# A change to a kernel

A Trainium2 kernel in Tile. Each change is traced through the code before it is run; then its result is given, and at the end why.

## The inputs

From the reference program:

~~~python
D_MODEL = 1024
BATCH = 1
SEQ = 128
DEPTH = 1
DEC_BATCH = 1
DEC_SEQ = 1024
PAST_LEN = 128
GRID_W = 64
RWKV_WIDTH = D_MODEL // 2
HEAD_SIZE = 64
RWKV_HEADS = RWKV_WIDTH // HEAD_SIZE
CONV_WIDTH = D_MODEL - RWKV_WIDTH
CONV_GROUPS = 8
DECAY_LORA = 64
AAA_LORA = 64
GATE_LORA = 128
D_FF = 4 * D_MODEL
RWKV_SPLITS = (RWKV_WIDTH, RWKV_WIDTH, RWKV_WIDTH, DECAY_LORA, DECAY_LORA, AAA_LORA, AAA_LORA, GATE_LORA)
RWKV_OFFSETS = [int(o) for o in np.cumsum(RWKV_SPLITS)[:-1]]
RWKV_COLS = int(sum(RWKV_SPLITS))
IN_COLS = RWKV_COLS + 3 * CONV_WIDTH
NORM_EPS = 1e-6
GN_EPS = HEAD_SIZE * 1e-5
kernel_name = "hybrid_rwkv7_shortconv_diffusion_step"
_first_inputs = setup_inputs
_narrow_inputs = setup_inputs
~~~

The reference program's inputs, by name, type and shape:

~~~text
x_prompt: float32 [1, 128, 1024]
x_sample: float32 [1, 1024, 1024]
c: float32 [1, 1024]
state_rwkv_fwd: float32 [1, 1, 8, 64, 64]
state_rwkv_bwd: float32 [1, 1, 8, 64, 64]
c_ctx: float32 [1024]
w_mod: float32 [1, 1024, 6144]
b_mod: float32 [1, 6144]
norm1_g: float32 [1, 1024]
w_in: float32 [1, 1024, 3456]
mu_shift: float32 [1, 1920]
w0_f: float32 [1, 512]
w_w2_f: float32 [1, 64, 512]
w0_b: float32 [1, 512]
w_w2_b: float32 [1, 64, 512]
a0_f: float32 [1, 512]
w_a2_f: float32 [1, 64, 512]
a0_b: float32 [1, 512]
w_a2_b: float32 [1, 64, 512]
w_g2: float32 [1, 128, 512]
k_k: float32 [1, 512]
k_a: float32 [1, 512]
r_k: float32 [1, 8, 64]
ln_x_w: float32 [1, 512]
ln_x_b: float32 [1, 512]
conv_w: float32 [1, 3, 512]
conv_gain: float32 [1, 512]
w_out: float32 [1, 1024, 1024]
norm2_g: float32 [1, 1024]
w_ff1: float32 [1, 1024, 4096]
w_ff2: float32 [1, 4096, 1024]
final_g: float32 [1024]
~~~

## The kernel

This version passes the check below. Parts that the changes do not touch are left out, as marked.

~~~python
from contextlib import ExitStack
import concourse.bass as bass
import concourse.tile as tile
from concourse import mybir
from concourse._compat import with_exitstack
F32 = mybir.dt.float32
F32R = mybir.dt.float32r
F16 = mybir.dt.float16
AF = mybir.ActivationFunctionType
ALU = mybir.AluOpType
PSUM = bass.MemoryType.PSUM
DRAM = bass.MemoryType.DRAM
D = 1024
KD = D // 128
NT = 1152
TT = NT // 128
C = 64
NCH = NT // C
DFF = 4096
KAPPA = 0.6065306597126334
NN = 3
NW = NT // NN
class Order:
    HOP = {("pe", "dve"): 205.0, ("pe", "act"): 205.0, ("dve", "pe"): 170.0, ("act", "pe"): 185.0,
           ("act", "dve"): 150.0, ("dve", "act"): 130.0, ("act", "pool"): 170.0, ("pool", "dve"): 80.0,
           ("dve", "pool"): 150.0, ("pool", "act"): 110.0, ("pool", "pe"): 150.0}
    SLACK = 60.0
    LOAD = 1290.0
    TICK, COLUMNS = 10240.0 / 3, 3000.0
    class Task:
        def __init__(self, od, prio, gen, need=1):
            self.gen, self.prio, self.need = gen, prio, need
            self.ops, self.cond, self.ready, self.eager = [], None, None, False
            self.at = 0.0
            od.count += 1
            self.n = od.count
    def __init__(self):
        self.free = {"pe": 0.0, "dve": 0.0, "act": 0.0, "pool": 0.0, "dma": 0.0}
        self.log = {}
        self.columns = {}
        self.table = None
        self.sub = 0.0
        self.cur = None
        self.count = 0
        self.tasks = []
        self.banks, self.refs, self.held = {}, {}, set()
    @staticmethod
    def box(ap):
        st = ap.ap[0][0]
        p0, f0 = (ap.offset // st, ap.offset % st) if st else (0, ap.offset)
        f1 = f0 + sum((n - 1) * s for s, n in ap.ap[1:]) + 1
        return ap.tensor.name, p0, p0 + ap.ap[0][1], f0, f1
    def room(self, ap):
        b = self.box(ap)
        return (b[0], 0, 128, 0, 1 << 20) if b[0] in self.banks else b
    def start(self, eng, bi, bo, pe=None):
        t = 0.0
        if pe:
            t = self.sub + pe[1] * (1 if self.warm(self.sub) else 2)
        for wr, bs in ((False, bi), (True, bo)):
            for nm, p0, p1, f0, f1 in bs:
                for q0, q1, g0, g1, te_, en, w in self.log.get(nm, ()):
                    if (wr or w or nm in self.banks) and p0 < q1 and q0 < p1 and f0 < g1 and g0 < f1 and en != eng:
                        t = max(t, te_ + self.HOP.get((en, eng), 70.0))
        return t
    def emit(self, opts, outs, ins, fn, tail=0.0, pe=None, table=None):
        op = (opts, [self.room(a) for a in outs], [self.room(a) for a in ins], fn, tail, pe, table,
              self.cur is not None and self.cur.eager)
        if self.cur is None:
            return self.issue(op, self.choose(op)[1])
        for b in op[1] + op[2]:
            if b[0] in self.refs:
                self.refs[b[0]] += 1
        self.cur.ops.append(op)
    def post(self, fn):
        if self.cur is None:
            fn()
        else:
            self.cur.ops.append((None, (), (), fn, 0.0, None, None, False))
    def choose(self, op, at=0.0):
        best = None
        for eng, dur in op[0]:
            t = max(self.free[eng], self.start(eng, op[2], op[1], op[5]), at)
            u = max(t, self.free[eng] + self.switch(op))
            if best is None or u + dur < best[2]:
                best = (t if op[7] else u, eng, u + dur)
        return best
    def switch(self, op):
        return self.LOAD if op[6] and op[6] != self.table else 0.0
    def warm(self, t):
        return self.columns.get(int(t / self.TICK) - 1, 0.0) >= self.COLUMNS
    def behind(self, target, grace):
        k = int(self.now / self.TICK)
        return self.columns.get(k, 0.0) < target * (self.now / self.TICK - k) - grace
    def idle(self):
        return not any(t.ops for t in self.tasks)
    def issue(self, op, eng, at=0.0):
        opts, bo, bi, fn, tail, pe, table, _ = op
        t = max(self.free[eng] + self.switch(op), self.start(eng, bi, bo, pe), at)
        self.table = table or self.table
        d = dict(opts)[eng]
        if pe:
            k = int(t / self.TICK)
            if not self.warm(t):
                d *= 2
            self.columns[k] = self.columns.get(k, 0.0) + pe[0]
            self.sub = t + d * (0.5 if pe[2] else 0.0)
        e = self.free[eng] = t + d
        for w, bs in ((False, bi), (True, bo)):
            for nm, p0, p1, f0, f1 in bs:
                l = self.log.setdefault(nm, [])
                l.append((p0, p1, f0, f1, e + tail, eng, w))
                if len(l) > 40:
                    del l[0]
        return fn(eng)
    def last(self, name):
        l = self.log.get(name)
        return max(e[4] for e in l) if l else 0.0
    def free_banks(self):
        return [n for n, r in self.refs.items() if not r and n not in self.held]
    def bank(self):
        fr = self.free_banks()
        assert fr, "no bank left"
        n = min(fr, key=self.last)
        if self.cur is not None:
            self.fresh.append(n)
            self.held.add(n)
        return self.banks[n]
    def wait(self, t):
        self.cur.at = max(self.cur.at, t)
    def spawn(self, *a):
        self.tasks.append(Order.Task(self, *a))
    def advance(self, t):
        self.cur, self.fresh = t, []
        try:
            t.cond = next(t.gen)
        except StopIteration:
            t.gen = None
        self.cur = None
        for n in self.fresh:
            self.held.discard(n)
        t.ready = None
    def run(self, tasks):
        for t in tasks:
            self.spawn(*t)
        self.now = 0.0
        while self.tasks:
            moved = True
            while moved:
                moved = False
                for t in sorted(self.tasks, key=lambda t: (t.prio, t.n)):
                    while True:
                        while t.ops and t.ops[0][0] is None:
                            t.ops.pop(0)[3]()
                            moved = True
                        if t.ops or t.gen is None:
                            break
                        if t.cond is not None and not t.cond():
                            break
                        if len(self.free_banks()) < t.need:
                            break
                        self.advance(t)
                        moved = True
                self.tasks = [t for t in self.tasks if t.ops or t.gen is not None]
            best = None
            for t in self.tasks:
                if not t.ops:
                    continue
                if t.ready is None:
                    t.ready = self.choose(t.ops[0], t.at)
                s, eng, _ = t.ready
                if s < self.free[eng]:
                    t.ready = self.choose(t.ops[0], t.at)
            cand = [t for t in self.tasks if t.ops]
            if not cand:
                assert not self.tasks, "no task can go on"
                break
            f = min(cand, key=lambda t: (t.ready[0], t.prio, t.n))
            s0, eng = f.ready[0], f.ready[1]
            t = min((t for t in cand if t.ready[1] == eng and t.ready[0] <= s0 + self.SLACK),
                    key=lambda t: (t.prio, t.ready[0], t.n))
            r = self.choose(t.ops[0], t.at)
            if r != t.ready:
                t.ready = r
                if r[1] != eng or r[0] > s0 + self.SLACK:
                    continue
            op = t.ops.pop(0)
            for b in op[1] + op[2]:
                if b[0] in self.refs:
                    self.refs[b[0]] -= 1
            self.now = r[0]
            self.issue(op, r[1], t.at)
            t.ready, t.at = None, t.at if t.ops else 0.0
# ... lines 194 to 201 left out
):
    nc = tc.nc
    te, ve, se, ge, sy = nc.tensor, nc.vector, nc.scalar, nc.gpsimd, nc.sync
    od = Order()
    def size(ap):
        n = 1
        for _, c in ap.ap[1:]:
            n *= c
        return n
    def in_psum(ap):
        return ap.space == PSUM
    def aps(*xs):
        return [x for x in xs if isinstance(x, bass.AP)]
    def act(out, in_, func=AF.Copy, **kw):
        x = aps(kw.get("scale"), kw.get("bias"))
        d = (52 if in_psum(in_) else 94) + 47 * len(x) + size(in_) / 1.2
        od.emit([("act", d)], [out] + aps(kw.get("accum_out")), [in_] + x,
                lambda e: se.activation(out=out, in_=in_, func=func, **kw),
                table={AF.Ln: "ln", AF.Exp: "exp", AF.Tanh: "exp"}.get(func))
    def engines(eng, d):
        return [(e, d[e]) for e in ((eng,) if isinstance(eng, str) else eng)]
    ENG = {"dve": ve, "act": se, "pool": ge}
    def tt(out, a, b, op, eng="dve"):
        n = size(out)
        eng = ("dve", "pool") if eng == "any" else eng
        od.emit(engines(eng, {"dve": 69 + n * 1.04, "pool": 150 + n * 2.1}), [out], [a, b],
                lambda e: ENG[e].tensor_tensor(out=out, in0=a, in1=b, op=op))
    def tsc(out, a, s1, op0, s2=None, op1=None, eng="dve"):
        n, x = size(out), aps(s1, s2)
        d = {"dve": 69 + 61 * len(x) + n * (1.04 if in_psum(a) or in_psum(out) else 0.52),
             "pool": 260 + n * 3.4}
        def fn(e):
            if op1 is None:
                return ENG[e].tensor_scalar(out=out, in0=a, scalar1=s1, scalar2=None, op0=op0)
            return ENG[e].tensor_scalar(out=out, in0=a, scalar1=s1, scalar2=s2, op0=op0, op1=op1)
        od.emit(engines(eng, d), [out], [a] + x, fn)
    def stt(out, a, s, b, op0, op1):
        od.emit([("dve", 69 + size(out) * 1.04 + 61 * len(aps(s)))], [out], [a, b] + aps(s),
                lambda e: ve.scalar_tensor_tensor(out=out, in0=a, scalar=s, in1=b, op0=op0, op1=op1))
    def cp(out, in_, eng=("dve", "act")):
        n = size(out)
        d = {"dve": 69 + n * (1.04 if in_psum(in_) else 0.52), "act": (52 if in_psum(in_) else 94) + n / 1.2,
             "pool": 150 + n * 2.1}
        od.emit(engines(eng, d), [out], [in_],
                lambda e: se.activation(out=out, in_=in_, func=AF.Copy) if e == "act"
                else ENG[e].tensor_copy(out=out, in_=in_))
    def mul(out, in_, s):
        n = size(out)
        d = {"dve": 130 + n * (1.04 if in_psum(in_) else 0.52), "act": (99 if in_psum(in_) else 141) + n / 1.2}
        od.emit(engines(("dve", "act"), d), [out], [in_, s],
                lambda e: se.activation(out=out, in_=in_, func=AF.Copy, scale=s) if e == "act"
                else ve.tensor_scalar(out=out, in0=in_, scalar1=s, scalar2=None, op0=ALU.mult))
    def lin(out, in_, s, b, eng=("dve", "act")):
        n = size(out)
        d = {"dve": 191 + n * (1.04 if in_psum(in_) else 0.52), "act": (146 if in_psum(in_) else 188) + n / 1.2}
        od.emit(engines(eng, d), [out], [in_, s, b],
                lambda e: se.activation(out=out, in_=in_, func=AF.Identity, scale=s, bias=b) if e == "act"
                else ve.tensor_scalar(out=out, in0=in_, scalar1=s, scalar2=b, op0=ALU.mult, op1=ALU.add))
    def scan(out, a, b):
        od.emit([("dve", 80 + size(out) * 1.04)], [out], [a, b],
                lambda e: ve.tensor_tensor_scan(out=out, data0=a, data1=b, initial=0.0, op0=ALU.mult, op1=ALU.add))
    def fill(out, v):
        od.emit([("pool", 80 + size(out) * 0.9)], [out], [], lambda e: ge.memset(out, v))
    def pe_op(out, lhsT, rhs, fn):
        n, m = size(rhs), size(lhsT)
        f32 = lhsT.dtype == F32
        ldw = (m / 1.2 if lhsT.dtype != F16 else 20.0) + 5.0
        part = n * (2 if f32 else 1) / 2.4
        d = (part + max(part, ldw) if f32 else max(part, 26.0)) + 2.0
        if f32 and m == 64:
            d = max(80.0, 0.75 * d)
        elif f32 and m == 32:
            d /= 4
        cols = n * m * lhsT.ap[0][1] / 16384.0 * (4 if f32 else 1)
        od.emit([("pe", d)], [out], [lhsT, rhs], fn, 0.0, (cols, ldw, f32))
    def mm(out, lhsT, rhs, start=True, stop=True, **kw):
        pe_op(out, lhsT, rhs, lambda e: te.matmul(out, lhsT=lhsT, rhs=rhs, start=start, stop=stop, **kw))
    def tr(out, in_, identity):
        pe_op(out, in_, identity, lambda e: te.transpose(out=out, in_=in_, identity=identity))
    def dma(out, in_):
        n = size(out) * 4 * out.ap[0][1]
        od.emit([("dma", max(480.0, n / 350.0))], [out], [in_], lambda e: sy.dma_start(out=out, in_=in_), 1900.0)
    def split(src, hi, lo, eng="dve"):
        cp(hi, src)
        tt(lo, src, hi.bitcast(F32), ALU.subtract, eng)
    const = ctx.enter_context(tc.tile_pool(name="const", bufs=1))
    l_pool = ctx.enter_context(ExitStack())
    lp = l_pool.enter_context(tc.tile_pool(name="lora", bufs=1, side="right"))
    dram = ctx.enter_context(tc.tile_pool(name="dram", bufs=1, space=DRAM))
    p1 = ctx.enter_context(tc.tile_pool(name="p1", bufs=1))
    raws = [p1.tile([128, KD, 128], F32, name=f"raw{i}") for i in range(2)]
    w2s = [p1.tile([128, 2, KD, 128], F32R, name=f"w2_{i}") for i in range(2)]
    h_pool = ctx.enter_context(ExitStack())
    hT = h_pool.enter_context(tc.tile_pool(name="hT", bufs=1)).tile([128, 2, KD, NT], F32R, name="hT")
    q_pool = ctx.enter_context(ExitStack())
    hp = q_pool.enter_context(tc.tile_pool(name="hp", bufs=1))
    bon_d = dram.tile([4, 128, NT], F32, name="bon_d")
    qr_d = dram.tile([4, 2, 128, NCH, 2 * C], F32, name="qr_d")
    kb_d = dram.tile([4, 2, 128, NCH, 2 * C], F32, name="kb_d")
    v_d = dram.tile([4, 128, NCH, C], F32, name="v_d")
    o_d = dram.tile([8, 128, NT], F32, name="o_d")
    x1_d = dram.tile([TT, 128, D], F32, name="x1_d")
    gate_d = dram.tile([2, 2, D], F32, name="gate_d")
    def x_rows(i):
        return x_prompt[0] if i == 0 else x_sample[0, (i - 1) * 128:i * 128, :]
    def y_rows(i):
        return y_prompt[0] if i == 0 else y_sample[0, (i - 1) * 128:i * 128, :]
    HALF = ((0, slice(0, 64)), (1, slice(64, 128)))
    psum = ctx.enter_context(ExitStack())
    banks = psum.enter_context(tc.tile_pool(name="banks", bufs=1, space=PSUM))
    psum.enter_context(tc.manual_schedule())
    bank_t = [banks.tile([128, 512], F32, name=f"bank{i}") for i in range(8)]
    for b in bank_t:
        nm = od.box(b)[0]
        od.banks[nm], od.refs[nm] = b, 0
    def ps_get(shape, dt=F32):
        b = od.bank()
        n = 1
        for x in shape[1:]:
            n *= x
        v = (b if dt == F32 else b.bitcast(dt))[:, 0:n]
        if len(shape) == 3:
            v = v.rearrange("p (a b) -> p a b", b=shape[2])
        elif len(shape) == 4:
            v = v.rearrange("p (a b c) -> p a b c", b=shape[2], c=shape[3])
        return v
    def flag(f, *a):
        od.post(lambda: f(*a))
    def mark(d, key, v=True):
        od.post(lambda: d.__setitem__(key, v))
    def count(d, key=0):
        od.post(lambda: d.__setitem__(key, (d.get(key, 0) if isinstance(d, dict) else d[key]) + 1))
    def hold(ps):
        b = od.box(ps)[0]
        od.fresh.remove(b)
        return b
    def free(b):
        flag(od.held.discard, b)
    def part(state, end):
        while not end():
            if state[1] is not None:
                yield lambda: end() or state[1]()
                if not state[1]():
                    return
            try:
                state[1] = next(state[0])
            except StopIteration:
                return
            yield
    ident = const.tile([128, 128], F32, name="ident")
    ge.memset(ident, 1.0)
    ge.affine_select(out=ident, in_=ident, pattern=[[-1, 128]], compare_op=ALU.is_equal,
                     fill=0.0, base=0, channel_multiplier=1)
    sc_t = const.tile([128, KD, 32], F32, name="sc")
    fill(sc_t, 0.0)
    sc = sc_t[:, :, 0:2]
    sel = const.tile([128, 2], F32, name="sel")
    ge.tensor_tensor(out=sel, in0=ident[:, 0:2], in1=ident[:, 32:34], op=ALU.add)
    for i in (64, 96):
        ge.tensor_tensor(out=sel, in0=sel, in1=ident[:, i:i + 2], op=ALU.add)
    eps = const.tile([128, 3], F32, name="eps")
# ... lines 363 to 365 left out
    ident16 = const.tile([128, 128], F16, name="ident16")
    nident16 = const.tile([128, 128], F16, name="nident16")
    eye16 = lp.tile([128, C], F16, name="eye16")
    ones_blk = hp.tile([128, 128], F32, name="ones_blk")
    mean_blk = lp.tile([128, 128], F32, name="mean_blk")
    ones_full = const.tile([128, 128], F32, name="ones_full")
    scan_m = hp.tile([128, 6, C + 1], F32, name="scan_m")
    wmask = lp.tile([128, 2, 128], F32, name="wmask")
    lmask = lp.tile([128, 2, 6, C], F16, name="lmask")
    def aff(t, pattern, op, v, base, cm):
        od.emit([("pool", 200 + size(t) * 2.1)], [t], [t],
                lambda e: ge.affine_select(out=t, in_=t, pattern=pattern, compare_op=op, fill=v, base=base,
                                           channel_multiplier=cm))
    def mask_task():
        fill(ones_blk, 0.0)
        fill(ones_blk[0:64, 0:64], 1.0)
        fill(ones_blk[64:128, 64:128], 1.0)
        fill(scan_m, 1.0)
        fill(scan_m[:, :, 0:1], 0.0)
        cp(ident16, ident, ("pool",))
        tsc(nident16, ident, -1.0, ALU.mult, eng="pool")
        for h, p in HALF:
            cp(eye16[p], ident[p, p], ("pool",))
        tsc(mean_blk, ones_blk, 1.0 / 64, ALU.mult, eng="pool")
        fill(ones_full, 1.0)
        fill(wmask, 1.0)
        fill(lmask, 0.0)
        yield
        for h, p in HALF:
            for d in range(2):
                sg = 1 if d == 0 else -1
                aff(wmask[p, d, 0:64], [[sg, 64]], ALU.is_gt, 0.0, 0, -sg)
                aff(wmask[p, d, 64:128], [[sg, 64]], ALU.is_ge, 0.0, 0, -sg)
                for l in range(6):
                    k = 1 << l
                    n, m = C // (2 * k), lmask[p, d, l, :]
                    v = m.rearrange("p (n two k) -> p n two k", two=2, k=k)[:, :, d, :]
                    off = k if d == 0 else 0
                    fill(v, -1.0)
                    aff(v, [[-2 * k, n], [0, k]], ALU.is_ge, 0.0, -off, 1)
                    aff(v, [[2 * k, n], [0, k]], ALU.is_ge, 0.0, off + k - 1, -1)
                    aff(m, [[-1, 64]], ALU.not_equal, 1.0, 0, 1)
                    yield
    prm = const.tile([128, 160], F32, name="prm")
    rows = {}
    groups = [[("c", c_lat, 8), ("cctx", c_ctx.unsqueeze(0), 8), ("n1", norm1_g, 8), ("bm", b_mod, 48)],
              [("mu", mu_shift, 15), ("w0_f", w0_f, 4), ("w0_b", w0_b, 4), ("a0_f", a0_f, 4),
               ("a0_b", a0_b, 4), ("kk", k_k, 4), ("ka", k_a, 4), ("lnw", ln_x_w, 4), ("lnb", ln_x_b, 4),
               ("gain", conv_gain, 4), ("n2", norm2_g, 8), ("rk", r_k, 4), ("cw", conv_w, 12)]]
    n0 = 0
    for grp in groups:
        for nm, ap, n in grp:
            rows[nm] = n0
            n0 += n
    def par(nm, i):
        return prm[:, rows[nm] + i:rows[nm] + i + 1]
    der = const.tile([128, 72], F32, name="der")
    modc = const.tile([128, 48, 2], F32, name="modc")
    s1 = const.tile([128, KD, 2], F32, name="s1")
    s2 = const.tile([128, KD, 2], F32, name="s2")
    lw_w = hp.tile([128, 512], F32, name="lw_w")
    lw_a = hp.tile([128, 512], F32, name="lw_a")
    lw_g = lp.tile([128, 512], F32, name="lw_g")
    zin = lp.tile([128, 4, 2, C], F32, name="zin")
    th_w = hp.tile([128, NT], F32, name="th_w")
    al_s = hp.tile([128, NT], F32, name="al_s")
    sg_s = lp.tile([128, NT], F32, name="sg_s")
    def dcol(i):
        return der[:, i:i + 1]
# ... lines 435 to 437 left out
    for i in range(4):
        blocks += [19 + i, 23 + i, 15 + i]
    nsplit, nproj = [0], [0]
    ready = {}
    def w_cols(w, b, n=1):
        return w[0, :, b * 128:(b + n) * 128].rearrange("(k p) c -> p k c", p=128)
    def split_task():
        for i in range(2):
            dma(raws[i], w_in[0, :, blocks[i] * 128:(blocks[i] + 1) * 128].rearrange("(k p) c -> p k c", p=128))
        for i, cb in enumerate(blocks):
            if i >= 2:
                yield lambda: nproj[0] >= i - 1
            w2, raw = w2s[i % 2], raws[i % 2]
            for q in range(4):
                sl = slice(2 * q, 2 * q + 2)
                act(w2[:, 0, sl], raw[:, sl])
                tt(w2[:, 1, sl], raw[:, sl], w2[:, 0, sl].bitcast(F32), ALU.subtract, "any")
            count(nsplit)
            if i + 2 < len(blocks):
                c2 = blocks[i + 2]
                dma(raw, w_in[0, :, c2 * 128:(c2 + 1) * 128].rearrange("(k p) c -> p k c", p=128))
    def mod_rows(wm, R, b0, nb):
        ps = ps_get([128, nb * 128])
        for k in range(KD):
            g = slice(32 * (k % 4), 32 * (k % 4) + 32)
            mm(ps[g], sc_t[:, k, :], wm[:, k, 0:nb * 128], k < 4, k >= 4)
        cp(R[:, 0:nb * 128], ps)
        yield
        ps = ps_get([128, nb, 2])
        for b in range(nb):
            mm(ps[:, b, :], R[:, b * 128:(b + 1) * 128], sel)
        r = rows["bm"] + b0
        tt(modc[:, b0:b0 + nb, :], ps, prm[:, r:r + nb].unsqueeze(2).to_broadcast([128, nb, 2]), ALU.add)
        yield
    with tc.tile_pool(name="p0w", bufs=1) as pw, tc.tile_pool(name="p0", bufs=1) as p0:
        wms = [pw.tile([128, KD, 256], F32, name=f"wm{i}") for i in range(4)]
        R0 = [pw.tile([128, 256], F32, name=f"R{i}") for i in range(2)]
        xs_t = [p0.tile([128, D], F32, name=f"xt{i}") for i in range(TT)]
        junk = hT[:, 1, KD - 1, 0:D]
        h32s = [p0.tile([128, 512], F32, name=f"h32_{i}") for i in range(3)]
        prs = [p0.tile([128, 128], F32, name=f"pr{i}") for i in range(2)]
        zs = p0.tile([128, 4, 2, C], F32, name="zs")
        ss = p0.tile([128, 2, 16], F32, name="ss")
        def par_task(g):
            r = 0
            for nm, ap, n in groups[g]:
                src = {"rk": "o (n h) q -> (o n) (h q)", "cw": "o t (n q) -> (o t n) q"}.get(nm, "o (n q) -> (o n) q")
                src = ap.rearrange(src, h=2) if nm == "rk" else ap.rearrange(src, q=128)
                dma(prs[g][r:r + n, :], src)
                r += n
            yield
            ps = ps_get([128, 128])
            tr(ps[:, 0:r], prs[g][0:r], ident[0:r, 0:r])
            r0 = rows[groups[g][0][0]]
            cp(prm[:, r0:r0 + r], ps[:, 0:r], "dve")
            if g == 0:
                for w, nm in ((0, "c"), (1, "cctx")):
                    cv = prm[:, rows[nm]:rows[nm] + 8]
                    t = der[:, 50:58] if w == 0 else der[:, 42:50]
                    act(t, cv, AF.Tanh, scale=0.5)
                    tsc(t, t, 0.5, ALU.mult, 0.5, ALU.add)
                    tt(sc[:, :, w], t, cv, ALU.mult)
                mark(ready, "sc")
            else:
                yield lambda: "sc" in ready
                r0 = rows["mu"]
                tsc(der[:, 0:15], prm[:, r0:r0 + 15], -1.0, ALU.mult, 1.0, ALU.add)
                tsc(der[:, 15:30], prm[:, r0:r0 + 15], 0.5, ALU.mult)
                r0 = rows["w0_f"]
                tsc(der[:, 30:46], prm[:, r0:r0 + 16], 0.5, ALU.mult)
                r0 = rows["ka"]
                tsc(der[:, 58:62], prm[:, r0:r0 + 4], 0.5, ALU.mult)
                tsc(der[:, 62:66], prm[:, r0:r0 + 4], -0.5, ALU.mult, 1.0, ALU.add)
                for t, f, b in ((lw_w, w_w2_f, w_w2_b), (lw_a, w_a2_f, w_a2_b)):
                    dma(t[0:64], f[0])
                    dma(t[64:128], b[0])
                dma(lw_g, w_g2[0])
        def zin_task():
            for d, st in ((0, st_f), (1, st_b)):
                dma(zs[:, :, d, :], st[0, 0].rearrange("(j h) v k -> (h v) j k", h=2))
            yield
            ps = ps_get([128, 4, 2, C])
            for j in range(4):
                for d in range(2):
                    for h, p in HALF:
                        mm(ps[p, j, d, :], zs[p, j, d, :], ident[p, p])
            cp(zin, ps)
        def x_task():
            for i in range(TT):
                dma(xs_t[i], x_rows(i))
            for a, b in ((0, 5), (5, 9)):
                for i in range(a, b):
                    act(junk, xs_t[i], AF.Square, accum_out=ss[:, 0, i:i + 1])
                act(ss[:, 1, a:b], ss[:, 0, a:b], AF.Ln, scale=1.0 / D, bias=eps[:, 2:3])
                act(ss[:, 1, a:b], ss[:, 1, a:b], AF.Exp, scale=-0.5)
                for i in range(a, b):
                    tsc(xs_t[i], xs_t[i], ss[:, 1, i:i + 1], ALU.mult, eng=("dve", "pool"))
                    mark(ready, ("x", i))
                yield
        def mod_in_task():
            order = [b for q in range(4) for b in (2 * q, 8 + 2 * q)]
            for i in range(4):
                dma(wms[i], w_cols(w_mod, order[i], 2))
            yield lambda: "sc" in ready
            r = rows["n1"]
            for i, b in enumerate(order):
                yield from mod_rows(wms[i % 4], R0[i % 2], b, 2)
                if i + 4 < 8:
                    dma(wms[i % 4], w_cols(w_mod, order[i + 4], 2))
                if b >= 8:
                    k = b - 8
                    n1b = prm[:, r + k:r + k + 2].unsqueeze(2).to_broadcast([128, 2, 2])
                    stt(s1[:, k:k + 2, :], modc[:, b:b + 2, :], 1.0, n1b, ALU.add, ALU.mult)
                    mark(ready, ("s1", k))
                    mark(ready, ("s1", k + 1))
        def h_task(i0):
            h32 = h32s[i0]
            steps = [(k, lo, hi) for k in range(KD) for lo, hi in ((1, 5), (5, 9), (0, 1))]
            for k, lo, hi in steps[i0::3]:
                w, n = (1 if lo == 0 else 0), (hi - lo) * 128
                yield lambda: all(("x", i) in ready for i in range(lo, hi))
                ps = ps_get([128, 512])
                bank = hold(ps)
                for i in range(lo, hi):
                    tr(ps[:, (i - lo) * 128:(i - lo + 1) * 128], xs_t[i][:, k * 128:(k + 1) * 128], ident)
                yield lambda: ("s1", k) in ready
                lin(h32[:, 0:n], ps[:, 0:n], s1[:, k, w:w + 1], modc[:, k, w:w + 1])
                free(bank)
                sl = slice(lo * 128, hi * 128)
                cp(hT[:, 0, k, sl], h32[:, 0:n])
                tt(hT[:, 1, k, sl], h32[:, 0:n], hT[:, 0, k, sl].bitcast(F32), ALU.subtract, "any")
        sp = [split_task(), None]
        od.run([(0, par_task(0)), (1, x_task()), (1, mod_in_task()), (2, h_task(0)), (2, h_task(1)), (2, h_task(2)),
                (3, par_task(1)), (3, part(sp, lambda: nsplit[0] >= 2)), (4, mask_task()), (5, zin_task())])
    gm = lp.tile([128, 8, 2, NCH], F32, name="gm")
    eH = lp.tile([128, 8, NCH - 1], F32, name="eH")
    GROUPS = (1, 2, 0)
    TILES = [i for g in GROUPS for i in ((1, 2, 0) if g == 0 else range(3 * g, 3 * g + 3))]
    fs, ctx_f = q_pool, ctx.enter_context(ExitStack())
    if True:
        fw = fs.enter_context(tc.tile_pool(name="fw", bufs=1))
        wms = [fw.tile([128, KD, 128], F32, name=f"wm{i}") for i in range(2)]
        R1 = fw.tile([128, 128], F32, name="R1")
        gc, gr = fw.tile([128, 32], F32, name="gc"), fw.tile([32, 128], F32, name="gr")
        fz = fs.enter_context(tc.tile_pool(name="fz", bufs=1))
        def pads(pool, a, b, c):
            zp0[:] = [pool.tile([128, 130 + 4 * 66], F32, name=f"zp0_{i}") for i in range(a)]
            zpn[:] = [pool.tile([128, 6 * 66], F32, name=f"zpn_{i}") for i in range(b)]
            for z in zp0 + zpn:
                fill(z, 0.0)
            tmp[:] = [pool.tile([128, 6 * 66], F32, name=f"tmp{i}") for i in range(c)]
        zp0, zpn, tmp, zi, ti = [], [], [], [0, 0], [0]
        pads(fz, 2, 3, 3)
        def tl(name, shape, n, pool=None):
            return [(pool or fr).tile(shape, F32, name=f"{name}{i}") for i in range(n)]
        r_g, k_g = tl("r_g", [128, NW], 4, fz), tl("k_g", [128, NW], 4, fz)
        fr = fs.enter_context(tc.tile_pool(name="fr", bufs=1))
# ... lines 595 to 608 left out
        def pad(n, bufs=None):
            a, b = (zp0, zpn) if bufs is None else bufs
            if n == 0:
                z = a[zi[0] % len(a)]
                zi[0] += 1
                lat = z[:, 130:].rearrange("p (r q) -> p r q", q=66)
                return z, [(z[:, 1:129], z[:, 0:128], z[:, 2:130], slice(0, 128), None),
                           (lat[:, :, 1:65], lat[:, :, 0:64], lat[:, :, 2:66], slice(128, NW), 4)]
            z = b[zi[1] % len(b)]
            zi[1] += 1
            lat = z.rearrange("p (r q) -> p r q", q=66)
            return z, [(lat[:, :, 1:65], lat[:, :, 0:64], lat[:, :, 2:66], slice(0, NW), 6)]
        def rsh(ap, q):
            return ap if q is None else ap.rearrange("p (r q) -> p r q", q=64)
        def temp():
            ti[0] += 1
            return tmp[ti[0] % len(tmp)]
        def shifted(cb, n, ps, out, leave):
            z, views = pad(n)
            for v, _, _, sl, q in views:
                cp(v, rsh(ps[:, sl], q))
            leave()
            t, s = temp(), temp()
            for v, pv, nx, sl, q in views:
                tsc(rsh(t[:, sl], q), v, dcol(cb), ALU.mult)
                tt(rsh(s[:, sl], q), pv, nx, ALU.add, "any")
            stt(out, s[:, 0:NW], dcol(15 + cb), t[:, 0:NW], ALU.mult, ALU.add)
# ... lines 636 to 681 left out
        TARGET, GRACE, LAG = 4400.0, 800.0, 0.0
        takes, ntake, nlast, due, PACE = [], [0], [0], [0.0], [0.0]
        def proj_task(part):
            for i, cb in part:
                yield lambda: nsplit[0] > i
                w2 = w2s[i % 2]
                for n in range(NN):
                    if cb < 12:
                        w, j = cb // 4, cb % 4
                        if 3 * j + n >= 4:
                            q = 3 * j + n - 4
                            yield lambda: ("rkv"[w], q) in done
                    yield lambda: len(takes) < (3 if i == 15 else 2)
                    ps = ps_get([128, NW])
                    bank = hold(ps)
                    m = 0
                    for k in range(KD):
                        due[0] += PACE[0]
                        if PACE[0]:
                            yield lambda: od.now >= due[0] - 300.0 or od.behind(TARGET, GRACE) or od.idle()
                            if od.now >= due[0] - 300.0:
                                od.wait(due[0])
                        due[0] = max(due[0], od.now - LAG)
                        for a, b in ((0, 0), (0, 1), (1, 0)):
                            mm(ps, w2[:, a, k, :], hT[:, b, k, n * NW:(n + 1) * NW], m == 0, m == 3 * KD - 1)
                            m += 1
                    if i == len(blocks) - 1:
                        count(nlast)
                    if n == NN - 1:
                        count(nproj)
                    flag(takes.append, (cb, n, ps, bank))
                    yield
        def take_task(n):
            for _ in range(n):
                yield lambda: len(takes) > 0
                cb, g, ps, bank = takes.pop(0)
                take(cb, g, ps, lambda: free(bank))
                if cb >= 15:
                    count(ntake)
        kk_done, kd_done, kk_used = {}, {}, {}
        def kk_task():
            for j in range(4):
                for g in range(NN):
                    gs = slice(g * NW, (g + 1) * NW)
                    yield lambda: ("k", j, g) in got and (j == 0 or kk_used.get((j - 1, g), 0) == 2)
                    act(kk_j[:, gs], k_g[(3 * j + g) % 4], AF.Square, scale=par("kk", j))
                    ps = ps_get([128, NW])
                    mm(ps, ones_blk, kk_j[:, gs])
                    cp(kk_j[:, gs], ps)
                yield
                act(kk_j, kk_j, AF.Ln, bias=eps[:, 0:1])
                act(kk_j, kk_j, AF.Exp, scale=-0.5)
                tsc(kk_j, kk_j, 0.5, ALU.mult)
                for g in range(NN):
                    gs = slice(g * NW, (g + 1) * NW)
                    stt(kk_j[:, gs], k_g[(3 * j + g) % 4], par("kk", j), kk_j[:, gs], ALU.mult, ALU.mult)
                    mark(kk_done, (j, g))
                yield
        used = {}
        def use(q, *kinds):
            def f():
                for k in kinds:
                    used[k, q] = used.get((k, q), 0) + 1
                    if used[k, q] == {"r": 3, "k": 2, "v": 1}[k]:
                        done[k, q] = True
            od.post(f)
        def front_task(d):
            pd = slice(64 * d, 64 * d + 64)
            xh, P, Ep, En = xh_g[d], P_g[d], Ep_g[d], En_g[d]
            a, kd = a_g[d], kd_g[d]
            def v3(t):
                return t.rearrange("p (c t) -> p c t", t=C)
            for j in range(4):
                cols = slice(128 * j, 128 * j + 128)
                for g in range(NN):
                    gs = slice(g * NW, (g + 1) * NW)
                    q = 3 * j + g
                    r, k = r_g[q % 4], k_g[q % 4]
                    yield lambda: ("k", j, g) in got
                    ps = ps_get([128, NW])
                    mm(ps, lw_w[pd, cols], th_w[pd, gs])
                    act(xh[:, :, 1:65], ps.rearrange("p (c t) -> p c t", t=C), AF.Tanh,
                        scale=0.5, bias=dcol(30 + 4 * d + j))
                    tsc(xh[:, :, 1:65], xh[:, :, 1:65], 0.5, ALU.mult, 0.5, ALU.add)
                    fill(xh[:, :, 0:1], 0.0)
                    yield
                    ps = ps_get([128, NW])
                    mm(ps, lw_a[pd, cols], al_s[pd, gs])
                    act(a, ps, AF.Tanh, scale=0.5, bias=dcol(38 + 4 * d + j))
                    fl = "p c t -> p (c t)"
                    scan(P.rearrange(fl), scan_m.rearrange(fl), xh.rearrange(fl))
                    tt(xh, P, P[:, :, 32:33].to_broadcast([128, 6, C + 1]), ALU.subtract, "any")
                    act(Ep, xh, AF.Exp, scale=-KAPPA)
                    act(En, xh, AF.Exp, scale=KAPPA)
                    yield lambda: q < 1 or ("kd", q - 1) in done
                    tsc(kd, a, dcol(58 + j), ALU.mult, dcol(62 + j), ALU.add)
                    tt(kd, kd, k, ALU.mult, "any")
                    mark(kd_done, (j, g, d))
                    cp(gm[:, 2 * j + d, 0, 6 * g:6 * g + 6], Ep[:, :, 64], "act")
                    cp(gm[:, 2 * j + d, 1, 6 * g:6 * g + 6], En[:, :, 0], "act")
                    if d == 0:
                        eq, er, es = Ep[:, :, 0:64], Ep[:, :, 1:65], En[:, :, 1:65]
                    else:
                        eq, er, es = En[:, :, 1:65], En[:, :, 0:64], Ep[:, :, 0:64]
                    yield lambda: ("r", j, g) in got and (j, g) in kk_done
                    qr, kb = qr_g[d], kb_g[d]
                    stt(a, a, 1.0, kk_j[:, gs], ALU.add, ALU.mult)
                    tt(qr[:, :, 1, :], v3(r), er, ALU.mult, "any")
                    stt(qr[:, :, 0, :], v3(kk_j[:, gs]), 2.0, eq, ALU.mult, ALU.mult)
                    count(kk_used, (j, g))
                    for h, p in HALF:
                        tt(kb[p, :, 1 - h, :], v3(kd)[p], es[p], ALU.mult, "any")
                        tt(kb[p, :, h, :], v3(a)[p], es[p], ALU.mult, "any")
                    use(q, "r", "k")
                    cs = slice(6 * g, 6 * g + 6)
                    dma(qr_d[j, d, :, cs, :], qr.rearrange("p c a t -> p c (a t)"))
                    dma(kb_d[j, d, :, cs, :], kb.rearrange("p c a t -> p c (a t)"))
                e = gm[:, 2 * j + d]
                tt(eH[:, 2 * j + d, :], e[:, 0, 0:NCH - 1], e[:, 1, 1:NCH], ALU.mult)
        def value_task():
            for j in range(4):
                for g in range(NN):
                    gs = slice(g * NW, (g + 1) * NW)
                    q = 3 * j + g
                    yield lambda: (j, g, 0) in kd_done and (j, g, 1) in kd_done
                    t = bt_g[0]
                    tt(t, kd_g[0], kd_g[1], ALU.add, "any")
                    mark(done, ("kd", q))
                    yield lambda: ("r", j, g) in got
                    stt(t, r_g[q % 4], par("rk", j), t, ALU.mult, ALU.mult)
                    use(q, "r")
                    yield lambda: ("v", j, g) in got
                    v, vt = v_g[q % 4], vt_g[0]
                    for w0, n in ((0, 4), (4, 3)):
                        ps = ps_get([128, 4, 128])
                        for i in range(n):
                            tr(ps[:, i, :], v[:, 64 * (w0 + i):64 * (w0 + i) + 128], ident)
                        n0 = min(n, 6 - w0)
                        cp(vt[64:128, w0:w0 + n0, :], ps[64:128, 0:n0, 0:64])
                        b0 = 1 if w0 == 0 else 0
                        cp(vt[0:64, w0 + b0 - 1:w0 + n - 1, :], ps[0:64, b0:n, 64:128])
                        yield
                    ps = ps_get([128, NW])
                    mm(ps, ones_blk, t)
                    tt(t, ps, v[:, 64:64 + NW], ALU.mult)
                    use(q, "v")
                    dma(v_d[j, :, 6 * g:6 * g + 6, :], vt)
                    dma(bon_d[j, :, gs], t)
        def mod_task():
            order = list(range(16, 48))
            for i in range(2):
                dma(wms[i], w_cols(w_mod, order[i]))
            for i, b in enumerate(order):
                yield
                yield from mod_rows(wms[i % 2], R1, b, 1)
                if i + 2 < len(order):
                    dma(wms[i % 2], w_cols(w_mod, order[i + 2]))
            for g, b in ((0, 16), (1, 40)):
                cp(gc[:, 16 * g:16 * g + 16].rearrange("p (w b) -> p w b", b=8),
                   modc[:, b:b + 8, :].rearrange("p b w -> p w b"))
            yield
            ps = ps_get([128, 128])[0:32]
            tr(ps, gc, ident)
            cp(gr, ps)
            dma(gate_d.rearrange("g w (b q) -> (g w b) q", q=128), gr)
            r = rows["n2"]
            n2b = prm[:, r:r + 8].unsqueeze(2).to_broadcast([128, 8, 2])
            stt(s2, modc[:, 32:40, :], 1.0, n2b, ALU.add, ALU.mult)
        numbered = list(enumerate(blocks))
        od.run([(0, part(sp, lambda: nsplit[0] >= 16)), (1, front_task(0)), (1, front_task(1)), (0, kk_task()),
                (2, value_task(), 2), (3, proj_task(numbered[:15]), 2), (9, proj_task(numbered[15:16]), 4), (1, take_task(45), 0), (2, mod_task(), 2)])
        fs.close()
        sqs = h_pool.enter_context(tc.tile_pool(name="sqs", bufs=1)).tile([128, NT], F32, name="sqs")
        cf = ctx_f.enter_context(tc.tile_pool(name="cf", bufs=1))
        rb = ctx_f.enter_context(tc.tile_pool(name="rb", bufs=1))
        pads(cf, 1, 2, 1)
        cs_c = [cf.tile([128, 6 * 66], F32, name=f"cs{i}") for i in range(3)]
        oc_g = [cf.tile([128, NW], F32, name=f"oc{i}") for i in range(2)]
        NSLOT, NWORK, NLOAD, NB, PACE2 = 7, 4, 2, 2, 2250.0
        class Box:
            pass
        def sb(name, shape, dt=F32):
            return rb.tile(shape, dt, name=name)
# ... lines 865 to 870 left out
        for i in range(NSLOT):
            S = Box()
# ... lines 873 to 880 left out
        for i in range(NWORK):
            W = Box()
# ... lines 883 to 891 left out
        PACE[0] = PACE2
        py = [b for b in bank_t if od.box(b)[0] not in od.held][:2]
        for b in py:
            od.held.add(od.box(b)[0])
# ... lines 896 to 905 left out
        def load_task():
            for j, d, c0 in queue:
                yield lambda: len(slots) > 0 and len(bks) > 0
                Q = Box()
                Q.d, Q.c0, Q.done, Q.n, Q.rest = d, c0, [0], nq[0], False
# ... lines 911 to 922 left out
        def prep_worker(W):
            while True:
                yield lambda: len(loaded) > 0 or not more[0]
                if not loaded:
                    return
                Q = loaded.pop(0)
                more[0] -= 1
                od.cur.prio = 1 + 1e-3 * Q.n
                yield from prep_task(W, Q)
# ... lines 932 to 949 left out
        ANY = ("dve", "act", "pool")
        def prep_task(W, Q):
            S, bk, d = Q.S, Q.bk, Q.d
            X = S.X
            G, F, at, Al, P16, Fh = W.G, W.F, W.at, W.Al, W.P16, W.Fh
            def bc(t, n, p=slice(0, 128)):
                return t.unsqueeze(1).to_broadcast([p.stop - p.start, NB, n])
            def each(f):
                for i in range(NB):
                    for h, p in HALF:
                        f(p, i)
# ... lines 961 to 1023 left out
        def chain_step(j, d, c, psY, yi, kind):
            Q = Qs[j, d, c]
            i = c - Q.c0
            S = Q.S
            X, UV = S.X, S.UV
# ... lines 1029 to 1081 left out
        def chain_task(d):
            for j in range(4):
# ... lines 1084 to 1088 left out
                for c0 in range(0, NCH, NB):
# ... lines 1090 to 1092 left out
                    Q = Qs[j, d, first]
# ... lines 1094 to 1145 left out
        def finish_worker(g):
            for j in range(4):
                od.cur.eager = j == 3
                yield from finish_task(j, g, f1_g[g])
        def conv_norm_task():
            od.cur.eager = True
            for n in range(NN):
                sl = slice(n * NW, (n + 1) * NW)
                yield lambda: ntake[0] > 33 + n
                ps = ps_get([128, NW])
                mm(ps, ones_full, sqs[:, sl])
                act(sqs[:, sl], ps, AF.Ln, scale=1.0 / 512, bias=eps[:, 2:3])
                act(sqs[:, sl], sqs[:, sl], AF.Exp, scale=-0.5)
                mark(ready, ("rs", n))
        def wo_task():
            g0 = rows["gain"]
            gain = prm[:, g0:g0 + 4].unsqueeze(2).to_broadcast([128, 4, 128])
            yield lambda: nsplit[0] == len(blocks)
            for c in range(KD):
                raw, sl = raws[c % 2], slice(c * 128, (c + 1) * 128)
                dma(raw, w_cols(w_out, c))
                yield lambda: nlast[0] > c // 3
                tt(raw[:, 4:8], raw[:, 4:8], gain, ALU.mult, "any")
                split(raw, hT[:, 0, :, sl], hT[:, 1, :, sl], "any")
            mark(ready, "wo")
# ... lines 1171 to 1188 left out
        def o3_task():
            for x, i in enumerate(TILES):
                sl = slice(i * 128, (i + 1) * 128)
                o32, o2 = raws[x % 2], o2s[x % 3]
                yield lambda: ("o", x) in ready and ("fin", 3, i // 3) in ready
                dma(o32[:, 3], o_d[3, :, sl])
                split(o32[:, 3], o2[:, 0, 3], o2[:, 1, 3], "any")
                mark(ready, ("o3", x))
# ... lines 1197 to 1210 left out
        EARLY = 3
# ... lines 1212 to 1222 left out
    h2 = h2_pool.enter_context(tc.tile_pool(name="h2p", bufs=1, side="right")).tile([128, 2, KD, NT], F32R, name="h2")
# ... lines 1224 to 1227 left out
    NG = group_of[-1] + 1
    w2_f = []
    def w2_buf(m):
        return w1_f[(m + 1) % 2].rearrange("p a k c -> p a (k c)") if m == NB1 - 1 else w2_f[m % 3]
# ... lines 1232 to 1264 left out
    AHEAD = [3]
    fp_s, ff1_s = [ffw_task(), None], [ff1_task(), None]
    with tc.tile_pool(name="p3", bufs=1) as p3:
        def tl3(name, shape, n, dt=F32):
            return [p3.tile(shape, dt, name=f"{name}{i}") for i in range(n)]
        mxs, xts, h3s = tl3("mx", [128, D], 2), tl3("x3", [128, D], 2), tl3("h3", [128, 4, 128], 2)
        ss3 = tl3("ss", [128, 2], 2)
        ga = p3.tile([128, D], F32, name="ga")
# ... lines 1273 to 1311 left out
    fa = ctx.enter_context(tc.tile_pool(name="fa", bufs=1))
    raw_f.append(fa.tile([128, D], F32, name="rf"))
    w2_f += [fa.tile([128, 2, D], F32R, name=f"w2f{i}") for i in range(3)]
    rls = [fa.tile([128, NW], F32, name=f"rl{i}") for i in range(2)]
    f1_f = [fa.tile([128, 2, NT], F32R, name=f"f1f{i}") for i in range(4)]
    fb = ctx.enter_context(tc.tile_pool(name="fb", bufs=1))
    sf = fb.tile([128, 2, 16], F32, name="sf")
    facc = fb.tile([128, TT, D], F32, name="facc")
    f2q = []
    f1done = {}
    def f1_task():
        for x in range(NB1 * NN):
            yield lambda: len(f1q) > 0
            m, n, ps, bank = f1q.pop(0)
            AHEAD[0] = 2
            rl, f1, sl = rls[x % 2], f1_f[m % 4], slice(n * NW, (n + 1) * NW)
            act(rl, ps, AF.Relu)
            free(bank)
            tt(rl, rl, rl, ALU.mult)
            cp(f1[:, 0, sl], rl)
            tt(f1[:, 1, sl], rl, f1[:, 0, sl].bitcast(F32), ALU.subtract, "any")
            mark(f1done, (m, n))
# ... lines 1334 to 1352 left out
    def f2_task():
        for x in range(NG * TT * 2):
            yield lambda: len(f2q) > 0
            g, i, n, ps, bank = f2q.pop(0)
            fs = facc[:, i, n * 512:(n + 1) * 512]
            if g == 0:
                act(fs, ps)
            else:
                tt(fs, ps, fs, ALU.add)
            free(bank)
            count(f2n)
    late = []
    def y_load_task():
        yield lambda: nff1[0] == NB1
        h2_pool.close()
        lt = ctx.enter_context(tc.tile_pool(name="late", bufs=1, side="right"))
        late[:] = [lt.tile([128, D], F32, name=f"late{i}") for i in range(12)]
        for w in range(2):
            dma(late[9 + w], gate_d[1, w:w + 1, :].to_broadcast([128, D]))
        dma(late[11], final_g.unsqueeze(0).to_broadcast([128, D]))
        for x, i in enumerate(TILES):
            dma(late[x], x1_d[i])
        mark(f1done, "late")
# ... lines 1376 to 1395 left out
_INS = ['x_prompt', 'x_sample', 'c', 'state_rwkv_fwd', 'state_rwkv_bwd', 'c_ctx', 'w_mod', 'b_mod',
# ... lines 1397 to 1399 left out
_OUTS = [((1, 128, 1024), 'float32'), ((1, 1024, 1024), 'float32'),
         ((1, 1, 8, 64, 64), 'float32'), ((1, 1, 8, 64, 64), 'float32')]
def kernel(**inputs):
# ... lines 1403 to 1409 left out
    for name in _INS:
        a = _np.ascontiguousarray(inputs[name])
        arrays[f"in_{name}_dram"] = a
        args.append(nc.dram_tensor(f"in_{name}_dram", a.shape, _mybir.dt.from_np(a.dtype), kind="ExternalInput").ap())
    for i, (shape, dtype) in enumerate(_OUTS):
        dt = _mybir.dt.from_np(_np.dtype(dtype))
        args.append(nc.dram_tensor(f"out_{i}_dram", shape, dt, kind="ExternalOutput").ap())
# ... lines 1417 to 1422 left out
~~~

## The check

Each version is built for the chip and then run in the instruction-level simulator with its race detector on. The run must end, and the outputs must be finite and agree with the reference within bounds. A version can fail by a data race, a semaphore race, a deadlock, NaN or inf, wrong values, a read of memory that it has not written, or a refusal by the build. The simulator fills memory that was never written with NaN and refuses most reads of bytes that still belong to an earlier tile. Tile gives a tile its slot at its first write; tiles of one tag take their slots in the order in which the code first writes them, while other ready work may be reordered; a deadlock over slots is found when the kernel is built. The race detector takes semaphore waits and drains, with what follows from them, as order. Queue order serves between TensorE's matmuls and transposes, except in the row-tile case below; on another engine it does not order a compute instruction's write after an earlier compute instruction's read, whatever the distance. It also counts as data races, when nothing orders them, two engines on one PSUM bank and 32-partition quadrant, reads included; two matmuls from different row tiles of one tiling mode into one bank and quadrant; and two Pool instructions in which different Q7 cores both read or both write the same 16 partitions, the cores being counted from each operand's start partition. A wait on an engine's compute instruction covers its earlier compute instructions. Most reads of SBUF or PSUM bytes last written under another tensor's name are refused, padding included.

## Change 1, to the kernel above

~~~diff
--- before.py
+++ after.py
@@ -92,6 +92,10 @@
     def behind(self, target, grace):
         k = int(self.now / self.TICK)
         return self.columns.get(k, 0.0) < target * (self.now / self.TICK - k) - grace
+    def lack(self, target, grace):
+        k = int(self.now / self.TICK)
+        f = (self.columns.get(k, 0.0) + grace) / target
+        return (k + f if f < 1.0 else k + 1 + grace / target) * self.TICK
     def idle(self):
         return not any(t.ops for t in self.tasks)
     def issue(self, op, eng, at=0.0):
@@ -262,22 +266,22 @@
                 lambda e: ve.tensor_tensor_scan(out=out, data0=a, data1=b, initial=0.0, op0=ALU.mult, op1=ALU.add))
     def fill(out, v):
         od.emit([("pool", 80 + size(out) * 0.9)], [out], [], lambda e: ge.memset(out, v))
-    def pe_op(out, lhsT, rhs, fn):
+    def pe_op(out, lhsT, rhs, fn, parts=2):
         n, m = size(rhs), size(lhsT)
-        f32 = lhsT.dtype == F32
+        f32 = lhsT.dtype == F32 and parts == 2
         ldw = (m / 1.2 if lhsT.dtype != F16 else 20.0) + 5.0
-        part = n * (2 if f32 else 1) / 2.4
+        part = n * (2 if lhsT.dtype == F32 else 1) / 2.4
         d = (part + max(part, ldw) if f32 else max(part, 26.0)) + 2.0
         if f32 and m == 64:
             d = max(80.0, 0.75 * d)
         elif f32 and m == 32:
             d /= 4
-        cols = n * m * lhsT.ap[0][1] / 16384.0 * (4 if f32 else 1)
+        cols = n * m * lhsT.ap[0][1] / 16384.0 * (2 * parts if lhsT.dtype == F32 else 1)
         od.emit([("pe", d)], [out], [lhsT, rhs], fn, 0.0, (cols, ldw, f32))
     def mm(out, lhsT, rhs, start=True, stop=True, **kw):
         pe_op(out, lhsT, rhs, lambda e: te.matmul(out, lhsT=lhsT, rhs=rhs, start=start, stop=stop, **kw))
     def tr(out, in_, identity):
-        pe_op(out, in_, identity, lambda e: te.transpose(out=out, in_=in_, identity=identity))
+        pe_op(out, in_, identity, lambda e: te.transpose(out=out, in_=in_, identity=identity), 1)
     def dma(out, in_):
         n = size(out) * 4 * out.ap[0][1]
         od.emit([("dma", max(480.0, n / 350.0))], [out], [in_], lambda e: sy.dma_start(out=out, in_=in_), 1900.0)
@@ -348,6 +352,16 @@
             except StopIteration:
                 return
             yield
+    def warm_task(end):
+        yield
+        ps = ps_get([128, 2, 128])
+        bank = hold(ps)
+        while not end():
+            od.wait(od.lack(WARM, 600.0))
+            mm(ps, ident16, ident16.unsqueeze(1).to_broadcast([128, 2, 128]))
+            yield
+        free(bank)
+    WARM = 4000.0
     ident = const.tile([128, 128], F32, name="ident")
     ge.memset(ident, 1.0)
     ge.affine_select(out=ident, in_=ident, pattern=[[-1, 128]], compare_op=ALU.is_equal,
@@ -453,6 +467,7 @@
                 act(w2[:, 0, sl], raw[:, sl])
                 tt(w2[:, 1, sl], raw[:, sl], w2[:, 0, sl].bitcast(F32), ALU.subtract, "any")
             count(nsplit)
+            yield
             if i + 2 < len(blocks):
                 c2 = blocks[i + 2]
                 dma(raw, w_in[0, :, c2 * 128:(c2 + 1) * 128].rearrange("(k p) c -> p k c", p=128))
@@ -550,6 +565,7 @@
                     stt(s1[:, k:k + 2, :], modc[:, b:b + 2, :], 1.0, n1b, ALU.add, ALU.mult)
                     mark(ready, ("s1", k))
                     mark(ready, ("s1", k + 1))
+        hdone = [0]
         def h_task(i0):
             h32 = h32s[i0]
             steps = [(k, lo, hi) for k in range(KD) for lo, hi in ((1, 5), (5, 9), (0, 1))]
@@ -566,9 +582,10 @@
                 sl = slice(lo * 128, hi * 128)
                 cp(hT[:, 0, k, sl], h32[:, 0:n])
                 tt(hT[:, 1, k, sl], h32[:, 0:n], hT[:, 0, k, sl].bitcast(F32), ALU.subtract, "any")
+            count(hdone)
         sp = [split_task(), None]
         od.run([(0, par_task(0)), (1, x_task()), (1, mod_in_task()), (2, h_task(0)), (2, h_task(1)), (2, h_task(2)),
-                (3, par_task(1)), (3, part(sp, lambda: nsplit[0] >= 2)), (4, mask_task()), (5, zin_task())])
+                (3, par_task(1)), (3, part(sp, lambda: nsplit[0] >= 2)), (4, mask_task()), (5, zin_task()), (9, warm_task(lambda: hdone[0] == 3))])
     gm = lp.tile([128, 8, 2, NCH], F32, name="gm")
     eH = lp.tile([128, 8, NCH - 1], F32, name="eH")
     GROUPS = (1, 2, 0)
@@ -849,7 +866,7 @@
             stt(s2, modc[:, 32:40, :], 1.0, n2b, ALU.add, ALU.mult)
         numbered = list(enumerate(blocks))
         od.run([(0, part(sp, lambda: nsplit[0] >= 16)), (1, front_task(0)), (1, front_task(1)), (0, kk_task()),
-                (2, value_task(), 2), (3, proj_task(numbered[:15]), 2), (9, proj_task(numbered[15:16]), 4), (1, take_task(45), 0), (2, mod_task(), 2)])
+                (2, value_task(), 2), (3, proj_task(numbered[:15]), 2), (9, proj_task(numbered[15:16]), 4), (1, take_task(45), 0), (2, mod_task(), 2), (9, warm_task(lambda: nproj[0] >= 2))])
         fs.close()
         sqs = h_pool.enter_context(tc.tile_pool(name="sqs", bufs=1)).tile([128, NT], F32, name="sqs")
         cf = ctx_f.enter_context(tc.tile_pool(name="cf", bufs=1))
~~~

### Trace

1. Hunks in order.
 - `lack`: new method on `Order`; turns a column target into a model time.
 - `pe_op`/`tr`: new `parts`; changes only the modelled duration and columns of transposes, hence the emission order.
 - `warm_task`, `WARM`: holds one PSUM bank, 256 fp32 columns, and issues matmuls whose operands are both `ident16` [128,128] F16.
 - `split_task`: a bare `yield` between `count(nsplit)` and the next `dma(raw, ...)`.
 - `hdone`, `count(hdone)`: end counter of three h tasks.
 - Both `od.run` lists gain a `warm_task` at priority 9.

2. `lack` at the first trip. `self.now = 0.0`, so k = 0 and `columns.get(0, 0.0)` is 0. With target 4000 and grace 600, f = 600/4000 = 0.15, and the result is 0.15 * 3413.3 = 512 ns. If the columns already suffice, f >= 1 and the result lies in the next tick. Both branches are finite, so the arithmetic cannot trap the task.

3. `pe_op`. For an F32 `tr`, `f32` becomes False, `part` stays n*2/2.4 and columns use 2*parts = 2. No operand of the emitted instruction changes; the lambda is still `te.transpose(...)`. The third entry of the pe tuple becomes False, which only moves `self.sub`. This closes as a model change.

4. `split_task`. Does the `yield` break the raw buffers? At i = 0, the four quarters of `raws[0]` are read, `count(nsplit)` is posted, the wrapper `part` stores `state[1] = None` and yields, then resumes and emits the DMA of block 2 into `raws[0]`. At i = 1, nsplit reaches 2, so `while not end()` stops and the DMA of block 3 into `raws[1]` waits for the second run, where `next(state[0])` resumes with that DMA before the pass i = 2. In the middle, at nsplit = 16, the DMA of block 17 waits likewise for a later run. The order within one generator is still read, DMA, next read two blocks later. At the last block `i + 2 < len(blocks)` is false, so nothing is left behind the final yield. This closes on the generator's own order.

5. The warm bank. `ps_get([128, 2, 128])` takes 256 fp32 columns, 1 KiB, inside one 2 KiB bank, and `hold(ps)` in the same advance removes the name from `fresh`, so it remains in `held`. Each matmul has start and stop set by default. `free(bank)` posts the release after the end. Other tasks see seven banks; the `need` of 4 in the second run remains reachable, since that warm task ends at `nproj[0] >= 2`. Nobody reads the warm output.

6. Operand legality. `ident16` is F16 in SBUF, 128 partitions as stationary; the moving operand is a zero-step broadcast of 2 x 128 columns, 256 in all, below 512. fp32 lands in PSUM, as the Trainium skill's PSUM page requires for matmul. Nothing illegal here.

7. Who writes `ident16`, and when? The allocation is `ident16 = const.tile([128, 128], F16, name="ident16")`. The only printed writer is in `mask_task`: `cp(ident16, ident, ("pool",))`. `mask_task` is spawned as `(4, mask_task())` in the same first `od.run` as the new warm task. Lines 363 to 365 are left out, but they precede the tile's creation, so they cannot write it.

8. Is the copy emitted before the first warm matmul? `emit` inside a task only queues the op; `issue` calls the builder in the order `run` picks, by smallest `ready[0]`. `manual_schedule` is entered for this stretch, so the picked order is the program order.
 Pool side: `fill(sc_t, 0.0)` is issued directly at 80 + 256*0.9 = 310 ns. Then `mask_task` queues, ahead of the copy, `ones_blk` (128 columns, 195 ns), two half fills (64 columns, 138 ns each), `scan_m` (390 columns, 431 ns), and its first column (6 elements, 85 ns). The sum is about 987 ns, so the copy cannot start before about 1297 ns of model time. Any eps fills, or pool work from `x_task`, only add to this.

9. Warm side at start. The first advance stops at the bare `yield` with no ops and `cond` None, so the inner `while True` advances again at once, with `now` still 0. No other task has taken a bank: `par_task` and `zin_task` sit on their DMA ops, the h tasks wait on `("x", i)`, and `mod_in_task` waits on `"sc"`. `od.wait` sets `t.at` = 512 and the matmul is queued.
 `choose` takes the maximum of PE free (0), `start`, and 512. In `start` the weight term is 25*2 = 50 ns, and the log has no entry for `ident16`, since a write not yet issued leaves no trace. So `ready[0]` is 512.

10. Could something delay it past 1297? The only competing tasks for PE need DMA data first: `tr` in `par_task(0)` follows loads with a 1900 ns tail. A lower-priority-number candidate on PE within `SLACK` of 512 does not exist. At most the fills that start by 512 ns go first; the copy, which cannot start before about 1297, does not. `s0 = 512` therefore wins while the copy is still queued behind at least `scan_m`. There is no `yield lambda` on any ready mark for `ident16` in `warm_task`, which confirms that nothing else holds it.

11. Consequence. In emitted order the first matmul reads `ident16` before any instruction has written it. Tile derives dependencies from earlier accesses, so the later copy can only become a write after this read; it cannot feed it. The tile receives its slot at its first write, which has not happened, so the read meets either a tile without written bytes or NaN-filled memory.

12. The second `warm_task` runs after the first `od.run`, which drains every task, so its `ident16` is written. `hdone` reaches 3 after three `count` calls; termination is sound.

13. Weighing. One fault stands, deterministic because the scheduler is a fixed computation: the warm matmul at 512 ns precedes the `ident16` copy at about 1297 ns or later. The PSUM result is discarded, so wrong values are not the first symptom; the unwritten read itself is. A refusal at build over the same read is a smaller possibility. The forecast is a read of never-written memory.

Verdict before the run: it reads memory that it has not written, or goes out of bounds (chance of passing: 4 in 100).

### Result

The version read memory that it had not written, or went out of bounds.

~~~text
RuntimeError: Attempt to read data for sbuf tensor ident16_110 (id: 15) accessed memory that's uninitialized
~~~

## Trying a fix

Steps 7 to 9 found this fault: `ident16_110` in the message is the `ident16` tile that the first `warm_task` matmul reads before the copy in `mask_task` is issued. The repair must emit that copy before the first `od.run`; gating `warm_task` would instead delay its start.

~~~diff
--- before.py
+++ after.py
@@ -380,4 +380,5 @@
     ident16 = const.tile([128, 128], F16, name="ident16")
     nident16 = const.tile([128, 128], F16, name="nident16")
+    cp(ident16, ident, ("pool",))
     eye16 = lp.tile([128, C], F16, name="eye16")
     ones_blk = hp.tile([128, 128], F32, name="ones_blk")
@@ -397,5 +398,4 @@
         fill(scan_m, 1.0)
         fill(scan_m[:, :, 0:1], 0.0)
-        cp(ident16, ident, ("pool",))
         tsc(nident16, ident, -1.0, ALU.mult, eng="pool")
         for h, p in HALF:
~~~

Outside a task `od.cur` is None, so `emit` issues the copy at once, after the direct writes of `ident` and before either `warm_task` exists. Every warm matmul then follows the full write and gets its dependency. No tile or bank is added. The modelled Pool times shift, so the emission order of both runs may change and could expose a hidden race or bank shortage; the tasks' own waits make that unlikely. Chance of passing: 86 in 100.

The patched version passed the check.

The run confirms that writing `ident16` before the first `od.run` closes the fault; it was not run on a chip. The patch cures it and keeps both warm tasks. "must emit that copy before the first `od.run`" is too strong: a mark posted after the copy in `mask_task`, awaited in `warm_task`, would serve. "would instead delay its start" misleads: this patch also moves the modelled start, from 512 ns to at least 879 ns (310 + 419 + 150).

## Why change 1 failed

The deciding rule is the stated check on memory never written; the order comes from the code. `run` issues by model time and `log` holds issued ops only, so an op still queued in another task gives no dependency, and a copy emitted later cannot become the source of an earlier read. Before the change no printed op outside `mask_task` read `ident16` in the first `od.run`, and that run drains every task before it returns.

On a chip (not run) the harm is likely nil: no printed line reads the warm result, and the matmul uses the default `start=True`, so only the checker objects.

The trace in hindsight. Steps 8 to 10 decided it, and they hold. The recount agrees: 0.15 * 3413.3 = 512; 195.2 + 2 * 137.6 + 431 + 85.4 = 986.8; with 310.4 that is 1297.2.

The message says uninitialized, which fits both wordings of step 11, missing written bytes and NaN-filled memory, and does not choose between them. The result settles step 13's smaller possibility of a build refusal, which did not occur. Step 7 closed the left-out lines 363 to 365 properly, since they stand before the tile is created, but passed over lines 435 to 437, which are left out too and stand between the tile's creation and the first `od.run`; the message settles that they did not write `ident16` before the read. Step 8 allowed for unseen eps fills, which could only delay the copy.

No second fault was named, and the patched version's pass shows none that the first one hid. It fits steps 4, 5 and 12 on the raw buffers, the held bank and the end of the warm tasks, though no run tested those hunks alone.

To carry over. When a filler task is added to a scheduler that emits ops by model time, check that the write of each operand it reads is sure to be issued before the read: before the tasks start, earlier in the same task, or behind a mark posted after the write. A write still queued in another task leaves no dependency.
